# A change to a kernel

A Trainium2 kernel in raw Bass. Each change is traced through the code before it is run; then its result is given, and at the end why.

## The inputs

From the reference program:

~~~python
D_MODEL = 1024
BATCH = 1
SEQ = 256
DEPTH = 2
GRID_W = 64
CTX_LEN = 256
BLOCK = 128
ROPE_BASE = 10000.0
EPS = 1e-6
NEG_INF = -1e30
DA_HEADS = 4
DA_DIM = 32
DA_VDIM = 2 * DA_DIM
HY_WIDTH = 256
HY_SHORT = 3
HY_BANDS = 16
HY_EMB = 1 + 2 * HY_BANDS
HY_FF = 64
HY_SHIFT = 0.05
HY_FAST_DECAY = 0.3
HY_SLOW_DECAY = 1.5
HY_TARGET = 1e-2
WA_HEADS = 4
WA_KV_HEADS = 2
WA_GROUP = WA_HEADS // WA_KV_HEADS
WA_DIM = 64
WINDOW = 128
CF_WIDTH = 256
CF_TAPS = 31
N_BRANCH = 4
BRANCH_W = 256
N_GROUPS = 4
EXP_PER_GROUP = 4
N_EXPERTS = N_GROUPS * EXP_PER_GROUP
TOP_K = 2
D_EXPERT = 512
MOE_BLOCK = 256
OFF_A = 0
W_A = 4 * DA_HEADS * DA_DIM + DA_HEADS * DA_VDIM
OFF_B = OFF_A + W_A
W_B = 3 * HY_WIDTH
OFF_C = OFF_B + W_B
W_C = (WA_HEADS + 2 * WA_KV_HEADS) * WA_DIM
OFF_D = OFF_C + W_C
W_D = 2 * CF_WIDTH
OFF_G = OFF_D + W_D
D_IN = OFF_G + N_BRANCH * D_MODEL
kernel_name = 'hybrid_diffusion_trunk'
~~~

The reference program's inputs, by name, type and shape:

~~~text
x: float32 [1, 256, 1024]
c: float32 [1, 1024]
ctx: float32 [1, 256, 1024]
c_ctx: float32 [1024]
w_mod: float32 [2, 1024, 6144]
b_mod: float32 [2, 6144]
norm1_g: float32 [2, 1024]
norm2_g: float32 [2, 1024]
w_in: float32 [2, 1024, 6656]
b_gate: float32 [2, 4096]
da_qn: float32 [2, 32]
da_kn: float32 [2, 32]
da_lam: float32 [2, 4, 32]
da_subln: float32 [2, 64]
hy_conv_w: float32 [2, 3, 768]
hy_conv_b: float32 [2, 768]
hf_w1: float32 [2, 33, 64]
hf_b1: float32 [2, 64]
hf_w2: float32 [2, 64, 64]
hf_b2: float32 [2, 64]
hf_w3: float32 [2, 64, 64]
hf_b3: float32 [2, 64]
hf_w4: float32 [2, 64, 512]
hf_freq: float32 [2, 64]
hy_bias: float32 [2, 256]
wa_qn: float32 [2, 64]
wa_kn: float32 [2, 64]
wa_sink: float32 [2, 4]
cf_dw_w: float32 [2, 31, 256]
cf_dw_b: float32 [2, 256]
cf_ln_g: float32 [2, 256]
cf_ln_b: float32 [2, 256]
w_branch: float32 [2, 4, 256, 1024]
w_out: float32 [2, 1024, 1024]
w_rg: float32 [2, 1024, 4]
b_rg: float32 [2, 4]
w_re: float32 [2, 1024, 16]
b_re: float32 [2, 16]
w1: float32 [2, 16, 1024, 512]
w3: float32 [2, 16, 1024, 512]
w2: float32 [2, 16, 512, 1024]
~~~

## The kernel

This version passes the check below. Parts that the changes do not touch are left out, as marked.

~~~python
import math
from contextlib import ExitStack
import concourse.bass as bass
from concourse import mybir
import numpy as np
ALU = mybir.AluOpType
ACT = mybir.ActivationFunctionType
AX = mybir.AxisListType
F32 = mybir.dt.float32
I32 = mybir.dt.int32
U32 = mybir.dt.uint32
BF16 = mybir.dt.bfloat16
P = 128
D = 1024
KD = D // P
# ... lines 16 to 21 left out
PAIRS = NE // 2
HALF = P // 2
SIDE = HALF // 2
# ... lines 25 to 48 left out
def constants():
# ... lines 50 to 92 left out
    mask[:, 0, :] = np.where(i[None] <= i[:, None], 0, NEG)
    mask[:, 1, :] = np.where(i[None] >= i[:, None], 0, NEG)
    ca, sa = rope(32)
    cc, sc = rope(64)
    rank = np.tile(np.arange(4, 0, -1.0), (P, 1))
    before = (i[:, None] < i[None]) / 256.0
# ... lines 99 to 103 left out
    parts = dict(ident=np.eye(P), feat=featT, win=tiles(win2), mean=np.full((P, P), 1 / 256), dft=tiles(dft),
                 idft=tiles(idft), mask=mask.reshape(P, -1),
                 cosa=ca, sina=sa, cosc=cc, sinc=sc, rank=rank, before=before, expert=expert, token=token, slot=slot, heads=heads)
# ... lines 107 to 110 left out
    return np.concatenate(list(parts.values()), 1).astype(np.float32), at
CONST_AT = constants()[1]
NCONST = sum(n for _, n in CONST_AT.values())
# ... lines 114 to 116 left out
def with_side(l):
    return live(l) == TILES
def room(l):
    return HALF + (SIDE if with_side(l) else 0)
def more_blocks(l):
    return -(-(live(l) * P - room(l)) // P)
HOMES = (("ring", "w1"), ("odd", "w1"), ("ring", "w3"), ("odd", "w3"), ("ring", "w2"), ("odd", "w2"),
         ("early", ("w1", 0)), ("early", ("w1", 1)), ("early", ("w3", 0)), ("early", ("w3", 1)))
MATRICES = [(w, e, two) for e in range(PAIRS) for w in ("w1", "w3", "w2") for two in range(2)]
TURN = {m: i for i, m in enumerate(MATRICES)}
LAST_W2 = [("w2", PAIRS - 1, two) for two in range(2)]
SIDE_AT = P * PAIRS
MORE_AT = SIDE_AT + HALF * PAIRS
# ... lines 130 to 142 left out
def settled(groups):
    groups, i = list(groups), 1
# ... lines 145 to 171 left out
def gate_steps(l, chunks):
    return [s for c in chunks for v in range(live(l) // 2)
            for s in (("T", ("modB", l, c, v)), (spreader(c), ("modgate", l, c, v)))]
def filter_groups(l):
    net = [[("T", ("hf", l, n)), ("V", ("hfarg", l, n)), ("S", ("hfsin", l, n))] for n in (1, 2, 3)]
    net += [[("T", ("hf4", l, i)), ("V", ("hfwin", l, i)), ("S", ("hfsq", l, i))] for i in range(2)]
# ... lines 178 to 183 stand in the diff
    out += [("V", ("scale", l, n, t)) for t in tiles]
    return out
def modulated_half(l, n, half):
    out = [("V", ("modfin", l, n, half))]
    for k in range(4 * half, 4 * half + 4):
# ... lines 189 to 207 left out
def layer_order(l):
# ... lines 209 to 291 left out
    turned = lambda chunks: [[g] for c in chunks for g in modv_steps(*c)]
    o += merge(conformer[:12], spread(prepared("A") + projections, turned(with_da)))
# ... lines 294 to 297 left out
    o += settled(spread(conformer[12:] + spread(gate_groups(1, False), turned(in_da)),
                        units[:half] + spread(units[half:], ropes) + turns))
    o += settled(spread(spread(gate_groups(0, False), turned(in_wa)), attention("C")))
    net, spectrum = filter_groups(l + 1) if l + 1 < DEPTH else ([], [])
    o += merge(spread(gate_groups(2, False), turned(behind)), net)
    o += gate_steps(l, (4, 5))
    for t in range(tt):
        for hf in range(2):
            o += [("T", ("wo", l, t, hf))]
            if t == hf == 0 and spectrum:
                o += spectrum[0]
            if t == tt - 1 and hf == 1:
                o += [("S", ("sq", l, 2, u)) for u in range(t)] + [("V", ("rstd", l, 2, 0, t))]
            o += [("V", ("xup", l, t, hf))]
# ... lines 312 to 339 stand in the diff
        for hf in range(2):
            o += [("V", ("mixgate", l, t, hf))]
            o += [("V", ("xhalf", l, t, hf))]
    return o
def chunks_of(name):
    kind, l, rest = name[0], name[1], name[2:]
# ... lines 346 to 349 left out
    if kind in ("zD", "zDrest"):
# ... lines 351 to 355 left out
    if kind in ("zAk", "zC"):
# ... lines 357 to 371 left out
def plan_ring():
    users = [(i, e, n) for i, (e, n) in enumerate(ORDER) if e == "T" or n[0] == "modv"]
    first, last = {}, {}
# ... lines 375 to 378 left out
    chunks = list(first)
# ... lines 380 to 382 left out
    held, places, before = [None] * RING, [], []
# ... lines 384 to 390 left out
        before.append([h for h in dict.fromkeys(held[p:p + n]) if h is not None])
# ... lines 392 to 394 left out
CHUNK_AT = {name: i for i, (name, _) in enumerate(CHUNKS)}
FIRST_WIN = {l: next(name for name, _ in CHUNKS if name[:2] == ("win", l)) for l in range(DEPTH)}
def loads_before(i):
    return sum(PAIRS if CHUNKS[j][0][0] in ("w1", "w3", "w2") else 1
               for j in range(i) if PLACE[j] == PLACE[i])
def readers(name):
    kind, l, rest = name[0], name[1], name[2:]
    one = {"mod": ("S", "modrow"), "modT": ("V", "modcol"),
           "zB": ("S", "zBout"), "hf": ("V", "hfarg"), "hf4": ("V", "hfwin"), "fnorm": ("V", "fnorms"),
           "fdft": ("S", "fdftout"), "lnmean": ("V", "xc"), "lnvar": ("V", "lnv"), "vxT": ("S", "vxTout"),
           "dft": ("S", "dftout"), "idft": ("V", "hyout"), "gate": ("S", "gtanh"), "br": ("V", "gmul"),
           "zAq": ("S", "zAqout"), "zAk": ("S", "zAkout"), "zC": ("S", "zCout"),
           "qkTA": ("S", "qkToutA"), "qkTC": ("S", "qkToutC"), "pTA": ("S", "pToutA"), "pTC": ("S", "pToutC"),
# ... lines 408 to 413 stand in the diff
    if kind == "modB":
        return [(spreader(rest[0]), ("modgate", l, *rest))]
    if kind == "yA":
        return [("S", ("ysqA", l, *rest))]
    if kind == "hTpair":
# ... lines 419 to 421 left out
    if kind in ("zD", "zDrest"):
        return [("S" if rest[0] >= 2 else "V", ("zDout", l, *rest))]
    if kind in ("sA", "sC"):
# ... lines 425 to 455 left out
def build_trunk(nc, xin, ccol, crows, const, cols, rows, hfw, wr, wmod, win, wbr, wout, w1, w3, w2, out):
    with ExitStack() as ctx:
# ... lines 458 to 463 left out
        con = sb("con", [P, NCONST])
# ... lines 465 to 475 left out
        side_x = yT[0:HALF, 0, :, :].rearrange("p a n -> p (a n)")
        side_xT = yT[:, 1, 0, :].rearrange("p (k n) -> p k n", n=HALF)
        side_u = yT[0:HALF, 1, 1, :]
        side_uT = gth[:, 0, 0:256].rearrange("p (f n) -> p f n", n=HALF)
        side_y = gth[:, 1, :]
        side_gate, side_part = gtmp[0:HALF, 0, :], gtmp[0:HALF, 1, :]
        ct = gtmp[:, 0, 0:KD * 32]
        mr = sb("mr", [P, 2, 512])
        side_act, side_up_part = mr[0:HALF, 0, :], mr[0:HALF, 1, :]
# ... lines 485 to 534 left out
        xgT = part(m, 3072, KD, P)
# ... lines 536 to 555 left out
        at_rank = part(m, 4096, 2 * TILES, P + HALF)
# ... lines 557 to 584 left out
        ps = ctx.enter_context(nc.psum_tensor("ps", [P, BANKS, 512], F32))
# ... lines 586 to 589 left out
        def c(name, cols_=None):
            at, n = CONST_AT[name]
            return con[:, at:at + n]
        ident = c("ident")
# ... lines 594 to 603 left out
        tensor_done, vector_done, scalar_done, pool_done = (
            sem("tensor_done"), sem("vector_done"), sem("scalar_done"), sem("pool_done"))
# ... lines 606 to 624 left out
        tokens_turned = sem("tokens_turned")
        turned_low = sem("turned_low")
# ... lines 627 to 629 left out
        up_done = sem("up_done")
# ... lines 631 to 645 left out
        side_turned = sem("side_turned")
        side_xT_ready = sem("side_xT_ready")
# ... lines 648 to 652 left out
        side_up_done = sem("side_up_done")
# ... lines 654 to 671 left out
        done_of = {"T": tensor_done, "V": vector_done, "S": scalar_done, "P": pool_done}
# ... lines 673 to 689 left out
        early = {
            ("w1", 0): [(x[:, 2:4, :].rearrange("p t (h n) -> p (t h) n", h=2), "context"),
                        (fourths(con[:, CONST_AT["dft"][0]:CONST_AT["mask"][0]]), "context")],
            ("w1", 1): [(yT[:, :, :, :].rearrange("p a b n -> p (a b) n"), "branches"), (gates[:, :, :], "norm")],
            ("w3", 0): [(part(m, 8200, 3, 512), "attention"), (fourths(c("win")), "attention"),
                        (con[:, CONST_AT["mask"][0]:CONST_AT["mask"][0] + 512].unsqueeze(1), "attention"),
                        (part(m, 1280, 1, 512), "attention"), (mr[:, 1:2, :], "attention")],
            ("w3", 1): [(row[:, 0:512].unsqueeze(1), "branches"), (part(n_, 4096, 1, 512), "branches"), (spare[:, :, :], "branches"),
                        (part(n_, 4608, 1, 512), "router"), (wrt[:, :, :, :].rearrange("p l k n -> p (l k n)").unsqueeze(1), "router"),
                        (mr[:, 0:1, :], "router"), (part(m, 4096, 1, 512), "lists"), (part(m, 5632, 1, 512), "lists")]}
        def early_slices(w, two):
            return [ap[:, k, :] for ap, _ in early[w, two] for k in range(ap.shape[1])]
# ... lines 702 to 723 left out
        def behind_first(l, e):
            return l or not isinstance(e, int) or e
        def last_reader(w, l):
            if with_side(l):
                return {"w1": side_gate_done, "w3": side_up_done, "w2": side_down_done}[w]
            return {"w1": gate_done, "w3": up_done, "w2": down_high}[w]
        block = ctx.enter_context(nc.Block())
        @block.sync
        def _(sp):
# ... lines 733 to 753 left out
            def load_last_columns(half, signal):
                for matrix in LAST_W2:
                    k = 0
                    for ap, _ in early[HOMES[TURN[matrix] % len(HOMES)][1]]:
# ... lines 758 to 763 left out
            sp.dma_start(con[:, 0:FILTER_AT], const[:, 0:FILTER_AT]).then_inc(ident_landed, 16)
            sp.dma_start(col[:], cols).then_inc(params_landed, 16)
            sp.dma_start(row[:], rows).then_inc(params_landed, 16)
            for i, (name, _) in enumerate(CHUNKS):
                for b in BEFORE[i]:
                    old, (engine, last) = CHUNKS[b]
                    if old[0] in experts_weights:
                        counted = PAIRS if with_side(old[1]) else (old[1] + 1) * PAIRS
# ... lines 772 to 776 left out
                if name[0] in experts_weights:
# ... lines 778 to 792 left out
                    if l:
                        sp.wait_ge(scalar_done, scalar("sq", l, 2, live(l) - 1))
                        load_early(("w1", 1), ("w1", 1, 1), "norm")
                    sp.wait_ge(tensor_done, tensor("hb", l, live(l) - 1, 1))
                    if with_side(l):
                        sp.wait_ge(side_gathered, 16)
                    sp.dma_start(odd_at["w3"], w3[l, 1]).then_inc(odd_landed["w3"], 16)
                    if not with_side(l):
                        load_early(("w3", 1), ("w3", 1, 1), "router")
                    sp.wait_ge(h2_stored, 16 * (live(l) + l * live(0)))
                    if not with_side(l):
                        sp.wait_ge(tokens_turned, base + 1)
                    sp.dma_start(odd_at["w2"], w2[l, 1]).then_inc(odd_landed["w2"], 16)
                    if not with_side(l):
# ... lines 807 to 812 left out
                    if l:
                        for matrix in MATRICES[len(HOMES):]:
                            used, done, _ = MATRICES[TURN[matrix] - len(HOMES)]
# ... lines 816 to 827 left out
                    with sp.If(count > room(l)):
                        sp.wait_ge(last_reader("w2", l), base + PAIRS)
                        with sp.Fori(0, more_blocks(l)) as b:
                            with sp.Fori(0, NE) as e:
# ... lines 832 to 835 left out
                                if with_side(l):
# ... lines 837 to 851 left out
                if name == ("wmod", 0, 2, 1):
                    sp.dma_start(con[:, FILTER_AT:REST_AT], const[:, FILTER_AT:REST_AT]).then_inc(filter_landed, 16)
                if name == ("win", 0, W_ZB):
                    sp.dma_start(con[:, REST_AT:NCONST], const[:, REST_AT:NCONST]).then_inc(const_landed, 16)
# ... lines 856 to 870 left out
        def _(pe):
# ... lines 872 to 878 left out
            for n, name in enumerate(STEPS["T"]):
# ... lines 880 to 892 left out
                        g = 32 * (k % 4)
                        last = pe.matmul(b[g:g + 32, :], cc[:, 32 * k:32 * k + 32], chunk3(part_of, 4)[:, k % 4, :],
                                         start=(k < 4), stop=(k >= 4), skip_group_check=True)
                    last.then_inc(tensor_done, 1)
                elif kind == "modT":
                    pe.wait_ge(scalar_done, scalar("modrow", l, *rest))
# ... lines 899 to 904 stand in the diff
                    for k in range(4):
                        gate = mod[:, l, ch // 2, ch % 2 * 4 + k, v:v + 1]
                        last = pe.transpose(b[:, k * P:(k + 1) * P], gate.broadcast_to([P, P]), ident)
                    last.then_inc(tensor_done, 1)
                elif kind == "hT":
                    nn, k = rest
# ... lines 911 to 1002 left out
                elif kind == "vxT":
                    (i,) = rest
                    pe.wait_ge(vector_done, vector("vx", l))
                    for s in range(streams(l)):
                        for cch in range(2):
                            at = s * 256 + cch * P
                            last = pe.transpose(b[:, at:at + P], hu[:, 4 + cch, s, i * P:(i + 1) * P], ident)
# ... lines 1010 to 1043 left out
                elif kind == "qkTA":
                    (t,) = rest
                    pe.wait_ge(vector_done, vector("ropeA", l, t))
                    for j in range(0 if t < live(l) else 2, 4):
                        last = pe.transpose(b[:, j * P:(j + 1) * P], za[:, t, j * P:(j + 1) * P], ident)
                    last.then_inc(tensor_done, 1)
                elif kind == "qkTC":
                    (t,) = rest
                    pe.wait_ge(vector_done, vector("ropeC", l, t, 1 if t < live(l) else 0))
                    for j in range(3 if t < live(l) else 1):
                        at = 0 if j == 0 else 256 + (j - 1) * P
                        last = pe.transpose(b[:, j * P:(j + 1) * P], zc[:, t, at:at + P], ident)
# ... lines 1056 to 1064 left out
                elif kind == "sC":
                    t, h, _ = rest
# ... lines 1067 to 1072 left out
                elif kind in ("pTA", "pTC"):
                    t, h = rest
                    pe.wait_ge(vector_done, vector("p" + kind[2], l, t, h))
                    for k in range(4 if t < 2 else 2):
                        last = pe.transpose(b[:, k * P:(k + 1) * P], ee[unit_of(kind[2], t, h) % 3][:, 0, k * P:(k + 1) * P], ident)
# ... lines 1078 to 1097 left out
                elif kind == "yR":
                    (t,) = rest
                    pe.wait_ge(vector_done, vector("yrA", l, t))
                    for j in range(2):
                        last = pe.transpose(b[:, j * P:(j + 1) * P], ynq[:, j * P:(j + 1) * P], ident)
# ... lines 1103 to 1141 left out
                elif kind == "lgT":
                    pe.wait_ge(scalar_done, scalar("lgrow", l))
                    for t in range(live(l)):
                        last = pe.transpose(b[:, t * P:(t + 1) * P], mr[:, 0, t * P:(t + 1) * P], ident)
                    last.then_inc(tensor_done, 1)
                elif kind == "hb":
                    t, half = rest
                    for j in range(4):
                        last = pe.transpose(b[:, j * P:(j + 1) * P], hT[:, 4 * half + j, t * P:(t + 1) * P], ident)
                    last.then_inc(tensor_done, 1)
                elif kind == "rank":
# ... lines 1153 to 1162 left out
                elif kind == "list":
                    pe.wait_ge(vector_done, vector("slots", l))
# ... lines 1165 to 1169 left out
                elif kind == "sidelist":
                    pe.wait_ge(vector_done, vector("sideslots", l))
                    choices = [(q, t) for q in range(2) for t in range(live(l))]
                    for i, (q, t) in enumerate(choices):
                        last = pe.matmul(b[0:HALF, 0:NE], at_rank[:, q * TILES + t, P:P + HALF],
# ... lines 1175 to 1177 left out
                elif kind == "experts":
# ... lines 1179 to 1182 left out
                    side = with_side(l)
# ... lines 1184 to 1206 left out
                    def turn_tokens():
                        for k in range(KD):
                            last = pe.transpose(ps[:, k // 4, (k % 4) * P:(k % 4 + 1) * P], xg[:, k * P:(k + 1) * P], ident)
                        last.then_inc(tokens_turned, 1)
                    def turn_side():
                        for k in range(KD):
                            last = pe.transpose(ps[:, 7, k * HALF:(k + 1) * HALF], side_x[:, k * P:(k + 1) * P],
                                                ident[0:HALF, 0:HALF])
                        last.then_inc(side_turned, 1)
                    def both_halves(bnk, left, even, odd):
                        n_k = len(even)
                        for k in range(n_k):
                            pe.matmul(ps[0:HALF, bnk, :], left[:, k, 0:HALF], even[k],
                                      start=(k == 0), stop=(k == n_k - 1), skip_group_check=True)
                            last = pe.matmul(ps[HALF:P, bnk, :], left[:, k, HALF:P], odd[k],
# ... lines 1222 to 1247 left out
                    def gate_and_up(e):
                        pe.wait_ge(turned_low, base + e + 1)
                        pe.wait_ge(turned_high, base + e + 1)
                        if behind_first(l, e):
# ... lines 1252 to 1257 left out
                        both_halves(2, xgT, *of_pair("w1", e)).then_inc(gate_done, 1)
                        if side:
                            pe.wait_ge(side_xT_ready, e + 1)
                            if behind_first(l, e):
                                pe.wait_ge(side_y_ready, e)
                            four_quarters(7, side_xT, split_k(wg, wg2)).then_inc(side_gate_done, 1)
# ... lines 1264 to 1268 left out
                        both_halves(3, xgT, *of_pair("w3", e)).then_inc(up_done, 1)
                        if side:
                            if behind_first(l, e):
                                pe.wait_ge(y_high, base + e)
                            four_quarters(6, side_xT, split_k(wu, wu2)).then_inc(side_up_done, 1)
                    def turn_u(e):
                        pe.wait_ge(u_ready, base + e + 1)
                        for f in range(4):
                            last = pe.transpose(ps[:, u_bank, f * P:(f + 1) * P], inner[:, f * P:(f + 1) * P], ident)
                        last.then_inc(u_turned, 1)
                    def turn_side_u(e):
                        pe.wait_ge(side_u_ready, e + 1)
                        for f in range(4):
                            last = pe.transpose(ps[:, 2, f * HALF:(f + 1) * HALF], side_u[:, f * P:(f + 1) * P],
                                                ident[0:HALF, 0:HALF])
                        last.then_inc(side_u_turned, 1)
                    def down(e, more):
                        pe.wait_ge(uT_ready, base + e + 1)
                        weights_landed("w2", e)
                        if behind_first(l, e):
# ... lines 1289 to 1294 left out
                        if behind_first(l, e):
# ... lines 1296 to 1298 left out
                        if side:
                            pe.wait_ge(side_uT_ready, e + 1)
                            if more:
                                pe.wait_ge(side_xT_ready, e + 2)
# ... lines 1303 to 1321 left out
                    else:
# ... lines 1323 to 1330 left out
                        last.then_inc(tokens_turned, 1)
# ... lines 1332 to 1348 left out
                    with pe.If(count > room(l)):
                        with pe.Fori(0, more_blocks(l) * NE) as n_block:
                            pe.wait_ge(more_gathered[l], n_block * 16 + 16)
                            for k in range(KD):
                                last = pe.transpose(ps[:, k // 4, (k % 4) * P:(k % 4 + 1) * P], xg[:, k * P:(k + 1) * P], ident)
# ... lines 1354 to 1356 left out
                            for w, bnk in ((wg, 2), (wu, 3)):
                                for k in range(KD):
                                    last = pe.matmul(ps[:, bnk, :], xgT[:, k, :], w[:, k, :], start=(k == 0), stop=(k == KD - 1))
                            last.then_inc(more_tensor[l], 1)
                            pe.wait_ge(more_vector[l], n_block * 4 + 2)
                            for f in range(4):
                                last = pe.transpose(ps[:, u_bank, f * P:(f + 1) * P], inner[:, f * P:(f + 1) * P], ident)
# ... lines 1364 to 1376 left out
                    pe.nop().then_inc(tensor_done, 1)
# ... lines 1378 to 1380 left out
        def _(act):
            act.wait_ge(cond_landed, 16)
            for n, name in enumerate(STEPS["S"]):
# ... lines 1384 to 1582 left out
                elif kind == "hstore":
# ... lines 1584 to 1588 left out
                    act.nop().then_inc(scalar_done, 1)
                elif kind == "experts":
                    base = l * PAIRS
                    side = with_side(l)
                    rows_of = y_dram[0:SIDE_AT, :].rearrange("(e p) d -> e p d", p=P)
                    side_rows_of = y_dram[SIDE_AT:MORE_AT, :].rearrange("(e p) d -> e p d", p=HALF)
                    def turned(e):
                        act.wait_ge(tokens_turned, base + e + 1)
                        if behind_first(l, e):
                            act.wait_ge(up_done, base + e)
                        act.activation(xgT[:, 4:8, :], ps[:, 1, :].rearrange("p (k n) -> p k n", n=P), ACT.Copy)\
                           .then_inc(turned_high, 1)
                    def tanh(e):
                        act.wait_ge(gate_done, base + e + 1)
                        if behind_first(l, e):
                            act.wait_ge(u_ready, base + e)
                        act.activation(eth, ps[:, 2, :], ACT.Tanh, scale=0.5).then_inc(tanh_ready, 1)
                    def side_parts(e):
                        act.wait_ge(side_gate_done, e + 1)
                        if behind_first(l, e):
                            act.wait_ge(side_u_ready, e)
                        act.activation(side_part, ps[HALF:P, 7, :], ACT.Copy).then_inc(side_gate_part, 1)
                        act.wait_ge(side_gate_sum, e + 1)
                        act.activation(side_act, side_gate, ACT.Tanh, scale=0.5).then_inc(side_tanh, 1)
                        act.wait_ge(side_up_done, e + 1)
                        act.activation(side_up_part, ps[HALF:P, 6, :], ACT.Copy).then_inc(side_up_copied, 1)
# ... lines 1615 to 1618 left out
                    def result(e):
# ... lines 1620 to 1626 left out
                        if behind_first(l, e):
# ... lines 1628 to 1632 left out
                        if side:
                            act.wait_ge(side_y_ready, e + 1)
                            act.dma_start(side_rows_of[e, :, 0:FE], side_y[0:HALF, :]).then_inc(side_y_stored, 16)
                            act.dma_start(side_rows_of[e, :, FE:D], side_y[HALF:P, :]).then_inc(side_y_stored, 16)
                    def pair(e, more):
# ... lines 1638 to 1640 left out
                        if more:
                            turned(e + 1)
                        turned_u(e)
                        result(e)
                    turned(0)
# ... lines 1646 to 1656 left out
                    act.nop().then_inc(scalar_done, 1)
# ... lines 1658 to 1660 left out
        def _(gp):
# ... lines 1662 to 1665 left out
            for n, name in enumerate(STEPS["P"]):
# ... lines 1667 to 1692 left out
                elif kind == "experts":
                    tt = live(l)
                    base = l * PAIRS
                    side = with_side(l)
                    gp.wait_ge(h2_stored, 16 * (tt + l * live(0)))
                    gp.wait_ge(vector_done, vector("list", l))
                    for e in range(0 if side else 1, PAIRS):
                        if e:
                            gp.wait_ge(tokens_turned, base + e)
# ... lines 1702 to 1706 left out
                        if e:
                            gp.wait_ge(side_turned, e)
                        else:
                            gp.wait_ge(vector_done, vector("sidelist", l))
                        gp.indirect_dma_start(out=side_x, out_offset=None, in_=h2_dram,
                                              in_offset=bass.IndirectOffsetOnAxis(
                                                  ap=lst[0:HALF, PAIRS + e:PAIRS + e + 1], axis=0))\
                          .then_inc(side_gathered, 16)
                    gp.wait_ge(tokens_turned, base + PAIRS)
# ... lines 1716 to 1770 left out
                        with gp.Else():
                            gather_y(MORE_AT)
                    gp.nop().then_inc(pool_done, 1)
                else:
                    raise KeyError(kind)
# ... lines 1776 to 1781 stand in the diff
                v.wait_ge(vector_chain, links[0])
            def rsqrt(y, a, t, last=False):
                link(v.tensor_scalar(y.bitcast(I32), a.bitcast(I32), 1, None, ALU.logical_shift_right))
                link(v.tensor_scalar(y.bitcast(I32), y.bitcast(I32), -1.0, float(0x5f3759df), ALU.mult, ALU.add))
                for i in range(3):
# ... lines 1787 to 1792 left out
            def rope(zt, rs, l, t, parts, d, cosn, sinn):
                for k, (lo, hi, g0, gain) in enumerate(parts):
                    G = (hi - lo) // d
                    X = zt[:, t, lo:hi].rearrange("p (g d) -> p g d", d=d)
                    ins = v.tensor_tensor(X, X, rs[:, t, g0:g0 + G].unsqueeze(2).broadcast_to([P, G, d]), ALU.mult)
                    link(ins)
                    ins = v.tensor_tensor(X, X, rowp(l, gain, d).unsqueeze(1).broadcast_to([P, G, d]), ALU.mult)
# ... lines 1800 to 1809 left out
                    link(v.tensor_tensor(R, X, cs.unsqueeze(1).broadcast_to([P, G, d]), ALU.mult))
                    X4 = zt[:, t, lo:hi].rearrange("p (g a h q) -> p g a h q", a=2, h=2, q=q)
                    T4 = rt[:, 1, 0:hi - lo].rearrange("p (g a h q) -> p g a h q", a=2, h=2, q=q)
                    for h in range(2):
                        ins = v.tensor_tensor(T4[:, :, :, h, :], X4[:, :, :, 1 - h, :],
                                              sn[:, :, h, :].unsqueeze(1).broadcast_to([P, G, 2, q]), ALU.mult)
# ... lines 1816 to 1820 left out
            def first_max(one_hot, a, top, r, best, tt):
                A3 = lambda s: s.rearrange("p (t g) -> p t g", g=4)
                link(v.tensor_tensor(A3(r), a, top.unsqueeze(2).broadcast_to([P, tt, 4]), ALU.is_equal))
                link(v.tensor_tensor(A3(r), A3(r), c("rank").unsqueeze(1).broadcast_to([P, tt, 4]), ALU.mult))
                link(v.tensor_reduce(best, A3(r), AX.X, ALU.max))
                link(v.tensor_tensor(A3(one_hot), A3(r), best.unsqueeze(2).broadcast_to([P, tt, 4]), ALU.is_equal))
            def one_hot_ranks(l, columns, ranks_from, n_ranks):
                for q in range(2):
                    out = at_rank[:, q * TILES:q * TILES + live(l), columns].rearrange("p t (two r) -> p t two r", two=2)
                    shape = [P, live(l), 2, n_ranks]
                    table = c("slot")[:, ranks_from:ranks_from + n_ranks].unsqueeze(1).unsqueeze(1).broadcast_to(shape)
                    rank = place_rank[:, q, 0:live(l)].unsqueeze(2).unsqueeze(2).broadcast_to(shape)
                    last = v.tensor_tensor(out, table, rank, ALU.is_equal)
# ... lines 1834 to 1836 left out
            for n, name in enumerate(STEPS["V"]):
# ... lines 1838 to 1866 left out
                elif kind == "modcol":
# ... lines 1868 to 1872 left out
                    bm = col[:, l, C_BMOD + ch * 4:C_BMOD + ch * 4 + 4].unsqueeze(2).broadcast_to([P, 4, 2])
# ... lines 1874 to 1881 left out
                elif kind == "modv":
# ... lines 1883 to 1889 left out
                    if (block_, s) == (3, mod_streams(l, ch) - 1):
                        link(last)
                        chosen = mod[:, l, ch // 2, k0:k0 + 4, 0:s + 1]
                        bm = col[:, l, C_BMOD + ch * 4:C_BMOD + ch * 4 + 4].unsqueeze(2).broadcast_to([P, 4, s + 1])
# ... lines 1894 to 1900 left out
                elif kind == "modfin":
# ... lines 1902 to 1904 left out
                    g = col[:, l, at:at + 4].unsqueeze(2).broadcast_to([P, 4, ns])
# ... lines 1906 to 1914 left out
                elif kind == "scale":
                    nn, t = rest
                    last = v.tensor_scalar(scales[:, t, :], ident, small[:, 0, t:t + 1], None, ALU.mult)
# ... lines 1918 to 2023 left out
                elif kind == "spec":
# ... lines 2025 to 2029 left out
                    for f in range(2):
                        A, B, C = (fs[:, q, :].unsqueeze(1).broadcast_to([P, ns, 256]) for q in (f, 2 + f, 1 if f else 4))
# ... lines 2032 to 2139 left out
                elif kind == "yrA":
# ... lines 2141 to 2145 left out
                    last = v.tensor_scalar(ynq.rearrange("p (h d) -> p h d", h=4),
                                           small[:, 0, 8:12].unsqueeze(2).broadcast_to([P, 4, 64]), 1.0 - lam0, None, ALU.mult)
# ... lines 2148 to 2163 left out
                elif kind == "lgout":
# ... lines 2165 to 2167 left out
                    last = v.tensor_tensor(lg[:, 0:tt, :], lg[:, 0:tt, :],
                                           rowp(l, R_BR, 20).unsqueeze(1).broadcast_to([P, tt, 20]), ALU.add)
                    last.then_inc(vector_done, 1)
                elif kind == "picks":
# ... lines 2172 to 2180 left out
                    link(v.tensor_tensor(G4(rt16[:, 0:tt, :]), G4(lg[:, 0:tt, 4:20]),
                                         T4(oh).unsqueeze(3).broadcast_to(shape), ALU.mult))
# ... lines 2183 to 2189 left out
                    for q in range(2):
                        last = v.tensor_tensor(pick[:, q, 0:tt * NE].rearrange("p (t g j) -> p t g j", g=4, j=4),
                                               T4(oh).unsqueeze(3).broadcast_to(shape),
                                               T4(rtmp[:, 7 + 3 * q, 0:4 * tt]).unsqueeze(2).broadcast_to(shape), ALU.mult)
# ... lines 2194 to 2197 left out
                elif kind == "slots":
                    pk = pick[:, :, 0:tt * NE].rearrange("p q (t e) -> p q t e", e=NE)
                    for q in range(2):
                        last = v.tensor_tensor(token_of[:, q, 0:tt * NE].rearrange("p (t e) -> p t e", e=NE), pk[:, q],
                                               c("token")[:, 0:tt].unsqueeze(2).broadcast_to([P, tt, NE]), ALU.mult)
                    link(last)
                    v.wait_ge(tensor_done, tensor("rank", l))
                    b = bank(("rank", l))
                    link(v.tensor_scalar(ranks[:, 0:tt, :].rearrange("p t e -> p (t e)"), b[:, 0:tt * NE], 256.0, None, ALU.mult))
                    pd = both_picked[:, :, 0:tt * NE].rearrange("p q (t e) -> p q t e", e=NE)
                    link(v.tensor_tensor(pd, pk, ranks[:, 0:tt, :].unsqueeze(1).broadcast_to([P, 2, tt, NE]), ALU.mult))
                    link(v.tensor_reduce(place_rank[:, :, 0:tt], pd, AX.X, ALU.add))
                    last = one_hot_ranks(l, slice(0, P), 0, HALF)
                    last.then_inc(vector_done, 1)
                elif kind == "firstrows":
                    for q in range(2):
                        ranks_of = at_rank[:, q * TILES:q * TILES + tt, 0:P].rearrange("p t (two r) -> p t two r", two=2)
                        picked = pick[:, q, 0:tt * NE].rearrange("p (t e) -> p t e", e=NE)[:, :, 0:2]
                        last = v.tensor_tensor(first_rows[:, q, :, :].rearrange("p t (two r) -> p t two r", two=2), ranks_of,
                                               picked.unsqueeze(3).broadcast_to([P, tt, 2, HALF]), ALU.mult)
# ... lines 2218 to 2220 left out
                elif kind == "sideslots":
                    last = one_hot_ranks(l, slice(P, P + HALF), HALF, SIDE)
                    last.then_inc(vector_done, 1)
                elif kind == "list":
                    v.wait_ge(tensor_done, tensor("list", l))
                    of = bank(("list", l))[:, 0:NE].rearrange("p (e two) -> p two e", two=2)
                    v.tensor_copy(lst[0:HALF, 0:PAIRS], of[0:HALF, 0])
                    link(v.tensor_copy(lst[HALF:P, 0:PAIRS], of[HALF:P, 1]))
                    last = v.tensor_reduce(most, bank(("rank", l))[:, tt * NE:(tt + 1) * NE], AX.X, ALU.max)
                    last.then_inc(vector_done, 1)
                elif kind == "weighted":
                    pk = pick[:, :, 0:tt * NE].rearrange("p q (t e) -> p q t e", e=NE)
                    for q in range(2):
                        last = v.tensor_tensor(weight_of[:, q, 0:tt * NE].rearrange("p (t e) -> p t e", e=NE), pk[:, q],
                                               pw[:, q, 0:tt].unsqueeze(2).broadcast_to([P, tt, NE]), ALU.mult)
                    last.then_inc(vector_done, 1)
                elif kind == "sidelist":
                    v.wait_ge(tensor_done, tensor("sidelist", l))
                    of = bank(("sidelist", l))[:, 0:NE].rearrange("p (e two) -> p two e", two=2)
                    v.tensor_copy(lst[0:SIDE, PAIRS:NE], of[0:SIDE, 0])
                    last = v.tensor_copy(lst[SIDE:HALF, PAIRS:NE], of[SIDE:HALF, 1])
                    last.then_inc(vector_done, 1)
                elif kind == "weights1":
                    T4 = lambda a: a.rearrange("p (t g) -> p t g", g=4)
                    top, best, second = (rtmp[:, 2, 4 * i:4 * i + tt] for i in range(3))
                    v.tensor_tensor(T4(rtmp[:, 0, 0:4 * tt]), lg[:, 0:tt, 0:4], top.unsqueeze(2).broadcast_to([P, tt, 4]),
# ... lines 2247 to 2249 left out
                elif kind == "weights2":
                    v.wait_ge(scalar_done, scalar("rexp", l))
                    T4 = lambda a: a.rearrange("p (t g) -> p t g", g=4)
                    total, one, p2 = (rtmp[:, 4, 4 * i:4 * i + tt] for i in range(3))
                    v.tensor_reduce(total, T4(rtmp[:, 3, 0:4 * tt]), AX.X, ALU.add)
                    link(v.tensor_scalar(one, rtmp[:, 9, 0:tt], 1.0, None, ALU.add))
                    v.reciprocal(total, total)
                    link(v.reciprocal(p2, one))
# ... lines 2258 to 2263 stand in the diff
                    link(v.tensor_copy(flag, most))
                    pk = pick[:, :, 0:tt * NE].rearrange("p q (t e) -> p q t e", e=NE)
                    pd = both_picked[:, :, 0:tt * NE].rearrange("p q (t e) -> p q t e", e=NE)
                    rk, ex, mo, st = (a[:, :, 0:tt] for a in (place_rank, place_expert, place_more, place_step))
                    link(v.tensor_tensor(pd, pk, c("expert").unsqueeze(1).unsqueeze(1).broadcast_to([P, 2, tt, NE]), ALU.mult))
# ... lines 2269 to 2272 left out
                    link(v.scalar_tensor_tensor(out=ry, in0=ex, scalar=float(HALF), in1=rk, op0=ALU.mult, op1=ALU.add))
                    per_expert, at = HALF, 0
                    ends = [(HALF, SIDE, SIDE_AT - HALF)] if with_side(l) else []
# ... lines 2276 to 2282 left out
                        link(v.tensor_scalar(st, rk, float(room(l) + P * k), float(NE * P - P), ALU.is_ge, ALU.mult))
                        link(v.tensor_tensor(ry, ry, st, ALU.add))
                    last = v.tensor_copy(idx.rearrange("p (a t) -> p a t", t=TILES)[:, :, 0:tt], slotf[:, :, 0:tt])
                    last.then_inc(vector_done, 1)
                elif kind == "experts":
# ... lines 2288 to 2303 stand in the diff
                         .then_inc(gate_ready, 1)
                    def side_activated(e):
                        v.wait_ge(side_gate_part, e + 1)
                        v.tensor_tensor(side_gate, ps[0:HALF, 7, :], side_part, ALU.add).then_inc(side_gate_sum, 1)
                        v.wait_ge(side_tanh, e + 1)
                        v.scalar_tensor_tensor(out=side_act, in0=side_act, scalar=1.0, in1=side_gate, op0=ALU.add, op1=ALU.mult)\
                         .then_inc(side_act_ready, 1)
                    def hidden(e):
                        v.wait_ge(gate_ready, base + e + 1)
                        v.wait_ge(up_done, base + e + 1)
                        v.tensor_tensor(inner, gated, ps[:, 3, :], ALU.mult).then_inc(u_ready, 1)
                    def side_hidden(e):
                        v.wait_ge(side_up_copied, e + 1)
                        v.tensor_tensor(side_part, ps[0:HALF, 6, :], side_up_part, ALU.add).then_inc(side_up_sum, 1)
# ... lines 2318 to 2320 left out
                    def result(e):
# ... lines 2322 to 2328 left out
                        if behind_first(l, e):
# ... lines 2330 to 2338 left out
                    def side_result(e):
                        v.wait_ge(side_u_turned, e + 1)
                        v.tensor_copy(side_uT, ps[:, 2, 0:4 * HALF].rearrange("p (f n) -> p f n", n=HALF))\
                         .then_inc(side_uT_ready, 1)
                        v.wait_ge(side_down_done, e + 1)
                        if behind_first(l, e):
                            v.wait_ge(side_y_stored, e * 32)
                        v.tensor_copy(side_y, ps[:, 7, :]).then_inc(side_y_ready, 1)
                    def pair(e, more):
                        activated(e)
                        if side:
                            side_activated(e)
                        hidden(e)
# ... lines 2352 to 2358 stand in the diff
                            mixing_of(e)
# ... lines 2360 to 2369 stand in the diff
                        v.tensor_copy(row_weight[HALF:P, :], of[HALF:P, 1])
                        link(v.tensor_copy(row_token[:, 0, :], lst[:, 0:PAIRS]))
                        link(v.tensor_scalar(row_token[:, 1, :], row_token[:, 0, :], float(P), None, ALU.subtract))
                    pair(0, True)
                    if side:
                        with v.Fori(1, PAIRS - 1) as e:
# ... lines 2376 to 2382 left out
                    with v.If(count > room(l)):
# ... lines 2384 to 2387 left out
                        with v.Fori(0, more_blocks(l) * NE) as n_block:
# ... lines 2389 to 2396 left out
                            v.tensor_copy(xgT, ps[:, 0:2, :].rearrange("p a (k n) -> p (a k) n", n=P)).then_inc(more_vector[l], 1)
# ... lines 2398 to 2409 left out
                    v.nop().then_inc(vector_done, 1)
                elif kind == "diag":
                    v.wait_ge(tensor_done, tensor("experts", l))
                    for q in range(2):
                        for t in range(tt):
                            last = v.tensor_scalar(diag[:, q * TILES + t, :], ident, pw[:, q, t:t + 1], None, ALU.mult)
                    last.then_inc(vector_done, 1)
                elif kind == "mixgate":
                    t, half = rest
                    if with_side(l):
# ... lines 2420 to 2441 left out
def kernel(**inputs):
# ... lines 2443 to 2446 left out
    I = {k: _np.asarray(v) for k, v in inputs.items()}
# ... lines 2448 to 2459 left out
    arrays["crows"] = _np.broadcast_to(_np.stack([I["c"][0], I["c_ctx"]]), (P, 2, D))
    const, _ = constants()
# ... lines 2462 to 2521 left out
    arrays["rows"] = _np.broadcast_to(rows.reshape(1, -1), (P, DEPTH * NR))
# ... lines 2523 to 2535 left out
~~~

## The check

Each version is built for the chip and then run in the instruction-level simulator with its race detector on. The run must end, and the outputs must be finite and agree with the reference within bounds. A version can fail by a data race, a semaphore race, a deadlock, NaN or inf, wrong values, a read of memory that it has not written, or a refusal by the build. The simulator fills memory that was never written with NaN and refuses most reads of bytes that still belong to an earlier tile.

## Change 1, to the kernel above

~~~diff
--- before.py
+++ after.py
@@ -178,6 +178,8 @@
     spectrum = [[("T", ("fnorm", l)), ("V", ("fnorms", l))]]
     spectrum += [[("T", ("fdft", l, m)), ("S", ("fdftout", l, m))] for m in range(4)]
     return net, spectrum
+def kept_busy(l, where, n):
+    return [("T", ("busy", l, where, n))] if n else []
 def norm_steps(l, n, tiles):
     out = [("S", ("sq", l, n, t)) for t in tiles]
     out += [("V", ("rstd", l, n, tiles[0], tiles[-1] + 1))]
@@ -312,28 +314,35 @@
     o += [g[0] for g in spectrum[1:]]
     o += [("V", ("scale", l, 2, t)) for t in range(tt - 1)]
     normed = norm_steps(l, 2, [tt - 1])
+    o += kept_busy(l, "norm", 0 if with_side(l) else 5)
     o += normed[:1] + [g[1] for g in spectrum[1:]] + normed[1:] + modulated_steps(l, 2)
     o += [("T", ("lg", l)), ("S", ("lgrow", l)), ("T", ("lgT", l)), ("V", ("lgout", l)), ("V", ("picks", l))]
     for t in range(tt):
         for hf in range(2):
             o += [("T", ("hb", l, t, hf)), ("S", ("hbout", l, t, hf))]
         o += [("S", ("hstore", l, t))]
-    o += gate_steps(l, (10, 11))
-    o += [("T", ("rank", l)), ("V", ("slots", l))]
+    o += kept_busy(l, "rank", 2 if with_side(l) else 3)
+    o += [("T", ("rank", l)), ("V", ("slots", l))] + gate_steps(l, (10, 11))
     if not with_side(l):
         o += [("V", ("firstrows", l))]
     o += [("T", ("list", l)), ("V", ("list", l))]
+    o += kept_busy(l, "list", 1)
     if with_side(l):
         o += [("V", ("sideslots", l)), ("T", ("sidelist", l)), ("V", ("sidelist", l))]
+        o += kept_busy(l, "sidelist", 3)
     o += [("V", ("weights1", l)), ("S", ("rexp", l)), ("V", ("weights2", l))]
     if not with_side(l):
         o += [("V", ("weighted", l))]
+    if with_side(l):
+        o += [("V", ("firstturned", l))]
     o += [("V", ("rows", l))]
     o += [("T", ("experts", l)), ("S", ("experts", l)), ("V", ("experts", l)), ("P", ("experts", l))]
     o += [("V", ("diag", l))] if with_side(l) else []
     if l + 1 < DEPTH:
         one, two = mod_steps(l + 1, [4]), mod_steps(l + 1, [5])
+        o += kept_busy(l, "boundary", 2)
         o += one[:2] + two[:2] + one[2:] + two[2:]
+        o += kept_busy(l, "gather", 4)
     if l + 1 < DEPTH:
         return o + boundary_steps(l)
     for t in range(tt):
@@ -408,6 +417,8 @@
            "yM": ("V", "yrA"), "yR": ("V", "ynA"), "yC": ("S", "yToutC"),
            "wo": ("V", "xup"), "lg": ("S", "lgrow"), "lgT": ("V", "lgout"), "hb": ("S", "hbout"), "rank": ("V", "list"),
            "mix": ("V", "mixgate"), "list": ("V", "list"), "sidelist": ("V", "sidelist")}
+    if kind == "busy":
+        return []
     if kind in one:
         e, k = one[kind]
         return [(e, (k, l, *rest))]
@@ -899,6 +910,11 @@
                     for j in range(4):
                         last = pe.transpose(b[:, j * P:(j + 1) * P], mr[:, rest[0] % 2, j * P:(j + 1) * P], ident)
                     last.then_inc(tensor_done, 1)
+                elif kind == "busy":
+                    _, n_products = rest
+                    for i in range(n_products):
+                        last = pe.matmul(b, ident, ident.unsqueeze(1).broadcast_to([P, 4, P]), start=True, stop=True)
+                    last.then_inc(tensor_done, 1)
                 elif kind == "modB":
                     ch, v = rest
                     pe.wait_ge(vector_done, vector(*mod_ready(l, ch)))
@@ -1776,6 +1792,16 @@
         @block.vector
         def _(v):
             links = [0]
+            def turned(l, e):
+                v.wait_ge(tokens_turned, l * PAIRS + e + 1)
+                if behind_first(l, e):
+                    v.wait_ge(up_done, l * PAIRS + e)
+                v.tensor_copy(xgT[:, 0:4, :], ps[:, 0, :].rearrange("p (k n) -> p k n", n=P)).then_inc(turned_low, 1)
+            def side_turned_out(e):
+                v.wait_ge(side_turned, e + 1)
+                if behind_first(0, e):
+                    v.wait_ge(side_up_done, e)
+                v.tensor_copy(side_xT, ps[:, 7, :].rearrange("p (k n) -> p k n", n=HALF)).then_inc(side_xT_ready, 1)
             def link(ins):
                 links[0] += 1
                 ins.then_inc(vector_chain, 1)
@@ -2258,6 +2284,10 @@
                     link(v.scalar_tensor_tensor(out=pw[:, 0, 0:tt], in0=p2, scalar=0.5, in1=total, op0=ALU.mult, op1=ALU.mult))
                     last = v.tensor_tensor(pw[:, 1, 0:tt], pw[:, 0, 0:tt], rtmp[:, 9, 0:tt], ALU.mult)
                     last.then_inc(vector_done, 1)
+                elif kind == "firstturned":
+                    turned(l, 0)
+                    side_turned_out(0)
+                    v.nop().then_inc(vector_done, 1)
                 elif kind == "rows":
                     link(v.tensor_copy(tok, c("token")))
                     link(v.tensor_scalar(most, most, 256.0, None, ALU.mult))
@@ -2288,16 +2318,6 @@
                     base = l * PAIRS
                     side = with_side(l)
                     gated, inner = (es, u) if side else (eth, eth)
-                    def turned(e):
-                        v.wait_ge(tokens_turned, base + e + 1)
-                        if behind_first(l, e):
-                            v.wait_ge(up_done, base + e)
-                        v.tensor_copy(xgT[:, 0:4, :], ps[:, 0, :].rearrange("p (k n) -> p k n", n=P)).then_inc(turned_low, 1)
-                    def side_turned_out(e):
-                        v.wait_ge(side_turned, e + 1)
-                        if behind_first(l, e):
-                            v.wait_ge(side_up_done, e)
-                        v.tensor_copy(side_xT, ps[:, 7, :].rearrange("p (k n) -> p k n", n=HALF)).then_inc(side_xT_ready, 1)
                     def activated(e):
                         v.wait_ge(tanh_ready, base + e + 1)
                         v.scalar_tensor_tensor(out=gated, in0=eth, scalar=1.0, in1=ps[:, 2, :], op0=ALU.add, op1=ALU.mult)\
@@ -2352,7 +2372,7 @@
                         if side:
                             side_hidden(e)
                         if more:
-                            turned(e + 1)
+                            turned(l, e + 1)
                         if side and more:
                             side_turned_out(e + 1)
                         if not side:
@@ -2360,10 +2380,8 @@
                         result(e)
                         if side:
                             side_result(e)
-                    turned(0)
-                    if side:
-                        side_turned_out(0)
-                    else:
+                    if not side:
+                        turned(l, 0)
                         v.wait_ge(rows_weighed, 1)
                         of = ps[:, 7, 0:NE].rearrange("p (e two) -> p two e", two=2)
                         v.tensor_copy(row_weight[0:HALF, :], of[0:HALF, 0])
~~~

### Trace

1. Hunks in order.
- `kept_busy(l, where, n)`: yields one T step named `("busy", l, where, n)`, or nothing for n = 0.
- `layer_order`: adds busy steps "norm" (0 or 5), "rank" (2 or 3), "list" (1), "sidelist" (3), "boundary" (2) and "gather" (4). Moves `gate_steps(l, (10, 11))` behind `slots`. Adds V step `firstturned` before `rows` when `with_side(l)`.
- `readers`: `busy` has none.
- PE: `busy` multiplies `ident` by a broadcast `ident` into bank `b`, then increments `tensor_done`.
- V: `turned(l, e)` and `side_turned_out(e)` move to block level. They touch `xgT[:, 0:4]`, `side_xT`, banks 0 and 7, `turned_low` and `side_xT_ready`.
- V: `firstturned` calls both for e = 0, then a nop increments `vector_done`.
- V experts: local definitions go, the call becomes `turned(l, e + 1)`, and the opening `turned` runs only without side.

2. Busy operands. Is the matmul legal? The stationary operand is `ident`, [128, 128] in `con`. The moving operand is [128, 4, 128] with step 0 on the middle dim, so 512 columns of fp32. The output is one bank, 128 × 512 × 4 B = 2 KiB per partition, the limit the Trainium skill gives in its PSUM page. Every product has `start=True, stop=True`, so none depends on old bits. `ident` came with the first `con` load and earlier transposes use it. The early regions of `con` are `dft` up to `mask`, 512 columns starting at `mask`, and `win`; none is `ident`. The output is flat and the moving side has two free dims, but the element counts agree. The operand closes.

3. Busy names and counts. `name[0], name[1], name[2:]` gives rest = (where, n), and `_, n_products = rest` unpacks two. No emitted step has n = 0, so `last` is always bound. Labels differ within a layer: layer 0 has rank, list, sidelist, boundary, gather; layer 1 has norm, rank, list. No name repeats, so each has its own `tensor_done` value. `chunks_of` has omitted lines; its printed cases do not match `busy`.

4. Busy banks. Can a busy product overwrite a live bank? The lines that pick `b` and wait for the former user's readers are left out. What is printed is the `readers` table that feeds them. A busy step meets the readers of the bank's previous user like any T step. The next user finds an empty list, and that suffices, because only PE wrote the bank in between and the Trainium skill says matmuls start and complete in program order. After `experts` the first T step used to come from `mod_steps`, which needed the same protection from V and S readers. Nothing printed breaks it.

5. Moved gates. Does `rank`'s bank survive until `("V", "list")` reads its count columns? T order is now rank, modB for (10,0), (10,1), (11,0), (11,1) with four live tiles, then list. That is six users including rank and list. If `modB` needed rank's bank, it would wait for V list, which waits for T list behind it: a cycle. `ps` is [P, BANKS, 512] and 2 KiB slots make at most 8 banks; the code indexes bank 7, so there are 8. Six consecutive users need no second turn. Layer 1 has two modB steps. The busy "rank" step is before rank and "list" is after list. No cycle.

6. Data of the moved gates. `modB` reads `mod`, whose `mod_ready` wait stays. V does slots, then any V modgate, then list. T list waits for slots, which is earlier on V. The gate result must live until after the experts in both orders, so a later write adds no lifetime. It must also precede its reader after the experts, and does. S modgates still precede `rexp` and S experts. Closed.

7. Does `firstturned` deadlock? In layer 0, V now waits for `tokens_turned >= 1` before `rows`. Pool's printed prerequisites for pair 0 are `h2_stored`, `vector("list", l)` and `vector("sidelist", l)`. All precede `firstturned` on V or come from S hstore. PE does T sidelist, busy "sidelist", then experts, and `turn_tokens` supplies the count. `turn_side` supplies `side_turned`. The opening of PE's experts and its side branch are left out; no printed line makes them wait for `rows`. The printed Pool needs for the first gather do not include `rows` either. V weights1, S rexp, V weights2 run in order without experts. The wait is satisfiable.

8. Counts. Layer 0, e = 0: `tokens_turned >= 1`, no `up_done` wait, `turned_low` becomes 1. PE's `gate_and_up(0)` asks for 1. `side_xT_ready` becomes 1 and PE asks for `e + 1` = 1. In `pair(0, True)`, `turned(0, 1)` waits for `tokens_turned >= 2` and `turned_low` becomes 2; no second e = 0 conversion exists, since the old call is under `if not side`. A middle trip with e = 3 makes tile 4 wait for tokens 5 and `up_done >= 4`. In the last pair `more` is false. Layer 1 begins with `l * PAIRS + 1` and `up_done >= PAIRS`, the old numbers. `behind_first(0, e)` replaces `behind_first(l, e)` only for side work, which is layer 0. Counts close.

9. The nop. It increments `vector_done`, and the Trainium skill warns that a nop's increment may fire before earlier engine instructions complete. With weights2 = N, the nop is N+1 and rows is N+2. Could a waiter on N pass early? In layer 0 the consumers of `pw` shown are on V (`diag`); `weighted` is absent with side. A waiter on `rows` needs N+2, which requires weights2, nop and the last rows copy together. The tile copies signal through `turned_low` and `side_xT_ready` on the instructions themselves, so nobody relies on the nop for them. Waits for list and sidelist precede the gathers that release the nop. No printed wait can be fooled.

10. Memory around the earlier conversion. `xgT` is m 3072 to 4096, and `at_rank` is 8 × 192 = 1536 elements from 4096, so they adjoin without overlap. S already wrote `xgT[:, 4:8]` before `rows` could be known finished. The new early write is m 3072 to 3584. `side_xT` is in `yT`, away from `side_x` at index 0. `rows` uses `most`, `pick`, `both_picked`, `place_*` and `idx`; their declarations are left out. PE may now start gate 0, and S may write `eth`, `side_part` and `mr`, while V is in `rows`. `side_part` is in `gtmp`, `side_act` in `mr`; the printed lines of `rows` touch neither. `eth`'s place is unseen. No printed overlap exists.

11. Banks during early products. Banks 2, 3, 6 and 7 are written earlier than before. V's last read of the rank bank is in `list`, before Pool may gather. `rows` reads `most` in SBUF, no PSUM. `gate_and_up` waits for `turned_low`, behind V's modgates, and `turned_high`, behind S's. V's first experts read of PSUM waits for `tanh_ready`. Neighbouring V instructions: weights2's last op writes `pw`, the copies write `xgT` and `side_xT`, and rows begins with `tok`; none depends on the other without a link.

12. Weighing. No fault follows from the printed lines. The riskiest new access is V's write of `xgT[:, 0:4]` before `rows`, closed for its data by `v.wait_ge(tokens_turned, l * PAIRS + e + 1)` and for its reader by `pe.wait_ge(turned_low, base + e + 1)`. What remains open is a possible overlay of `rows`' scratch with `xgT` or `eth`, in lines left out. The forecast is a pass.

Verdict before the run: it passes the check (chance of passing: 77 in 100).

### Result

The version passed the check. It also gave the right result on a Trainium2 chip.

## Why change 1 passed

A near version failed with a data race:

~~~text
RaceCondition: Single-core race (core 0)
WRITE(con) without proper synchronization with prior op READ(con) which is PE instruction #2906, but this WRITE is only synchronized with PE instructions through #2895. The current op is SDMA packets on HWDGE queue of SP (qSPDynamicHW) engines 0,1,2,3,4,5,6,7,8,9,10,11,12,13,14,15 (#180 on engine 0).
Prior Instruction I-4915 :  PE Matmult out=[dt.float32@ps_set+3072:[[4096, 128], [1, 512]]] in=[dt.float32@con_set:[[4506, 128], [1, 512]], dt.float32@con_set:[[4506, 128], [1, 128]]] start_tensor_calc=True stop_tensor_calc=True tile_size=(128, 128) tile_position=(0, 0) 
[cut]
~~~

From that version to this one:

~~~diff
--- before.py
+++ after.py
@@ -914,5 +914,5 @@
                     _, n_products = rest
                     for i in range(n_products):
-                        last = pe.matmul(b, ident, con[:, 0:512], start=True, stop=True)
+                        last = pe.matmul(b, ident, ident.unsqueeze(1).broadcast_to([P, 4, P]), start=True, stop=True)
                     last.then_inc(tensor_done, 1)
                 elif kind == "modB":
~~~

The busy products are added across the tail of each layer, and SP also reloads parts of `con` with expert weights through the `early` table. The `early` table lists these `con` ranges as targets: from `dft` up to `mask`, `fourths(c("win"))`, and 512 columns starting at `mask`. The new step has no wait of its own for its operands. It is safe because both operands are `ident`, which is 128 columns wide and first in `parts`, and `early` never names it: `pe.matmul(b, ident, ident.unsqueeze(1).broadcast_to([P, 4, P]), start=True, stop=True)`. The step-0 dimension supplies 512 moving columns from those 128.

The near version read `con[:, 0:512]`, which runs past `ident` into `feat` and what follows. Its message shows a Matmult reading `con` with `[1, 512]` and `[1, 128]`, and an SP DMA writing `con`, synchronized with PE only through #2895 while the reader is #2906. The written range is cut off. It is likely the `win` range, whose load carries the label "attention". That load's waits are left out; by the message they reach PE only through #2895, short of the filler product.

The deciding rule comes from the code and the message: a filler product may read only bytes that no later load reuses, or that load must wait for it.

The trace in hindsight. The forecast was right. Step 2 decided it: it listed the `con` ranges in `early` and found that "none is `ident`". One sentence of step 10 is false in part: S cannot write `mr` while V is in `rows`. In `side_parts` S first waits at `act.wait_ge(side_gate_sum, e + 1)`, and V gives that count in `side_activated`, after `rows`. The error only widened the set of writes that step 10 checked, so the forecast does not change. Step 12 ranked the write of `xgT[:, 0:4]` as the riskiest access, while the near run failed on the busy operand closed in step 2.

Steps 4 and 5 rested on the unprinted bank assignment. The message's partition step of 4096 elements agrees with 8 banks of 512. Step 7 rested on PE's unprinted opening of `experts`, and step 10 on unprinted declarations, `eth` among them. The passing run met no deadlock and no reported overlap there, and the chip gave the right result.

To carry over. When filler matmuls are added to keep the tensor engine busy, compare every column of their operands with the loads that later reuse that buffer, since those loads wait only for the readers they were written for.
